# A change to a kernel

A Trainium2 kernel in raw Bass. Each change is traced through the code before it is run; then its result is given, and at the end why.

## The inputs

From the reference program:

~~~python
D_MODEL = 1024
BATCH = 1
SEQ = 1024
DEPTH = 1
CHUNK = 64
Q_BLOCK = 128
MIX_WIDTH = D_MODEL
MLA_HEADS = 4
QK_NOPE_DIM = 128
QK_ROPE_DIM = 64
V_HEAD_DIM = 128
Q_LORA_RANK = 256
KV_LORA_RANK = 128
MLA_WIDTH = MLA_HEADS * V_HEAD_DIM
POOL_WIDTH = MIX_WIDTH - MLA_WIDTH
POOL_WINDOWS = (2, 4, 8, 16)
POOL_GROUPS = len(POOL_WINDOWS)
POOL_GROUP_DIM = POOL_WIDTH // POOL_GROUPS
IN_COLS = Q_LORA_RANK + KV_LORA_RANK + QK_ROPE_DIM + POOL_WIDTH
D_FF = ((8 * D_MODEL + 3 * 256 - 1) // (3 * 256)) * 256
ROPE_THETA = 10000.0
EPS = 1e-6
SM_SCALE = (QK_NOPE_DIM + QK_ROPE_DIM) ** -0.5
N_MOD = 6
kernel_name = "hybrid_mla_pool_adaln_block"
_drawn_inputs = setup_inputs
def setup_inputs(seed: int = 0) -> dict:
    key = jax.random.key(seed)
    ks = jax.random.split(key, 24)
    f32 = jnp.float32
    nrm = lambda k, shape, s: jax.random.normal(k, shape, f32) * s
    gain = lambda k, shape: 1.0 + 0.05 * jax.random.normal(k, shape, f32)
    x = jax.random.normal(ks[0], (BATCH, SEQ, D_MODEL), f32)
    c = jax.random.normal(ks[1], (BATCH, D_MODEL), f32)
    offset = jax.random.randint(ks[2], (BATCH, 1), 0, 8192, dtype=jnp.int32)
    positions = offset + jnp.arange(SEQ, dtype=jnp.int32)[None, :]
    return {
        "x": x,
        "c": c,
        "positions": positions,
        "w_ada": nrm(ks[3], (DEPTH, D_MODEL, N_MOD * D_MODEL), 0.5 * D_MODEL ** -0.5),
        "b_ada": nrm(ks[4], (DEPTH, N_MOD * D_MODEL), 0.02),
        "g_mix": gain(ks[5], (DEPTH, D_MODEL)),
        "w_in": nrm(ks[6], (DEPTH, D_MODEL, IN_COLS), D_MODEL ** -0.5),
        "g_q": gain(ks[7], (DEPTH, Q_LORA_RANK)),
        "g_kv": gain(ks[8], (DEPTH, KV_LORA_RANK)),
        "w_uq": nrm(ks[9], (DEPTH, Q_LORA_RANK, MLA_HEADS, QK_NOPE_DIM + QK_ROPE_DIM), Q_LORA_RANK ** -0.5),
        "w_uk": nrm(ks[10], (DEPTH, KV_LORA_RANK, MLA_HEADS, QK_NOPE_DIM), KV_LORA_RANK ** -0.5),
        "w_uv": nrm(ks[11], (DEPTH, KV_LORA_RANK, MLA_HEADS, V_HEAD_DIM), KV_LORA_RANK ** -0.5),
        "w_pool": nrm(ks[12], (DEPTH, POOL_GROUPS, POOL_GROUP_DIM, POOL_GROUP_DIM), POOL_GROUP_DIM ** -0.5),
        "pool_scale": gain(ks[13], (DEPTH, POOL_WIDTH)),
        "w_o": nrm(ks[14], (DEPTH, MIX_WIDTH, D_MODEL), MIX_WIDTH ** -0.5),
        "g_ffn": gain(ks[15], (DEPTH, D_MODEL)),
        "w_gate": nrm(ks[16], (DEPTH, D_MODEL, D_FF), D_MODEL ** -0.5),
        "w_up": nrm(ks[17], (DEPTH, D_MODEL, D_FF), D_MODEL ** -0.5),
        "w_down": nrm(ks[18], (DEPTH, D_FF, D_MODEL), D_FF ** -0.5),
        "g_final": gain(ks[19], (D_MODEL,)),
    }
def setup_inputs(seed=0):
    import zlib
    import numpy as np
    out = dict(_drawn_inputs(seed))
    spreads = {}
    factors = {'g_mix': 5.294,
     'g_q': 8.0,
     'g_kv': 8.0,
     'w_uk': 2.846,
     'pool_scale': 5.703,
     'g_ffn': 3.862}
    for name, (base, spread) in spreads.items():
        noise = np.random.default_rng([zlib.crc32(name.encode()), seed]).standard_normal(out[name].shape)
        drawn = base * np.exp(spread * noise) if base else spread * noise
        out[name] = __import__('jax').numpy.asarray(drawn.astype(out[name].dtype))
    for name, factor in factors.items():
        out[name] = (out[name] * factor).astype(out[name].dtype)
    return out
~~~

## The kernel

This version passes the check below. Parts that the changes do not touch are left out, as marked.

~~~python
from contextlib import ExitStack
import numpy as np
import concourse.bass as bass
from concourse import mybir
ALU = mybir.AluOpType
ACT = mybir.ActivationFunctionType
AX = mybir.AxisListType
F32 = mybir.dt.float32
F32R = mybir.dt.float32r
BF16 = mybir.dt.bfloat16
I32 = mybir.dt.int32
P = 128
SEQ = 1024
D = 1024
KT = D // P
NT = SEQ // P
HALF = 512
# ... lines 18 to 28 left out
PADW = 16
# ... lines 30 to 42 left out
KB = 1024
# ... lines 44 to 51 left out
def hybrid_block(nc, x, c, positions, w_ada, b_ada, g_mix, w_in, g_q, g_kv, w_uq, w_uk, w_uv,
# ... lines 53 to 57 left out
    def at(name, kb, shape, dt=F32):
        return nc.alloc_sbuf_tensor_at(name, shape, dt, offset=base + int(kb * KB))
# ... lines 60 to 63 left out
    U = at("U", 0, [P, GROUPS, PADW + SEQ])
    UR = at("UR", 0, [P, GROUPS, PADW + SEQ], F32R)
    WIN = at("WIN", 16.25, [P, 2, PADW + SEQ])
    ropeK = at("ropeK", 16.25, [P, 2, NT, 2, RH])
    ropeQ = at("ropeQ", 16.25, [P, 2, HEADS, 2, RH])
    QRD = at("QRD", 18.25, [P, 3, HEADS, 2, ROPE])
    WP = at("WP", 24.5, [P, 2, GROUPS, P], F32R)
    WPraw = at("WPraw", 26.5, [P, GROUPS, P])
    HT = at("HT", 32, [P, 2, KT, SEQ], F32R)
    HTf = at("HTf", 64, [P, KT, SEQ])
    ADA0 = at("ADA0", 32, [P, 4, 4, HALF])
    QRAW = at("QRAW", 32, [P, NT, HEADS, ROPE])
    QN = at("QN", 40, [P, 2, 2, HALF], F32R)
    POOLHI = at("POOLHI", 64, [P, GROUPS, SEQ], F32R)
    QS = at("QS", 64, [P, HEADS, SEQ], F32R)
    WTM = at("WTM", 96, [P, 2, KT, TM], F32R)
    WTMraw = at("WTMraw", 110, [P, KT, TM])
    LT = at("LT", 96, [P, 3, 2, SEQ], F32R)
    PR = at("PR", 96, [P, HEADS, SEQ])
    WUV = at("WUV", 120, [P, 2, HEADS, VD], F32R)
    WUVraw = at("WUVraw", 122, [P, HEADS, VD])
    WU = at("WU", 124, [P, 2, 2, KT, P], F32R)
    WUraw = at("WUraw", 124, [P, 2, 2, KT, P])
    ADAS = at("ADAS", 124, [P, 4, 4, HALF])
    QLhi = at("QLhi", 124, [P, HEADS, SEQ], F32R)
    QLlo = at("QLlo", 156, [P, HEADS, SEQ], F32R)
    ADA1 = at("ADA1", 140, [P, 2, 4, HALF])
    WUQ = at("WUQ", 140, [P, 2, 2, HEADS, NOPE + ROPE], F32R)
    WUQraw = at("WUQraw", 146, [P, 2, HEADS, NOPE + ROPE])
    WUK = at("WUK", 152, [P, 2, HEADS, LAT], F32R)
    WUKraw = at("WUKraw", 152, [P, HEADS, NOPE])
# ... lines 95 to 100 stand in the diff
    COS = at("COS", 192, [P, NT, RH])
    SIN = at("SIN", 193, [P, NT, RH])
    GQ = at("GQ", 194, [P, QR])
    GKV = at("GKV", 195, [P, LAT])
    ROWS = at("ROWS", 195.5, [P, P])
    ANG = at("ANG", 176, [P, NT, RH])
    TURN = at("TURN", 177, [P, NT, RH])
    SHALF = at("SHALF", 178, [P, NT, RH])
    SQUART = at("SQUART", 179, [P, NT, RH])
    SHROW = at("SHROW", 180, [P, 2, HALF])
    QH0 = at("QH0", 124, [P, HEADS, 2, HALF], F32R)
    QL0 = at("QL0", 156, [P, HEADS, 2, HALF], F32R)
    WO0lo = at("WO0lo", 140, [P, KT, HALF], F32R)
    WO0raw = at("WO0raw", 140, [P, KT, HALF])
    WO1hi = at("WO1hi", 96, [P, KT, HALF], F32R)
    WO1_KB = [112 + 2 * k for k in range(6)] + [124, 176]
    WO1lo = [at(f"WO1lo{k}", kb, [P, HALF], F32R) for k, kb in enumerate(WO1_KB)]
    WO1raw = [at(f"WO1raw{k}", kb, [P, HALF]) for k, kb in enumerate(WO1_KB)]
    WOhi = [[(QH0, QL0)[k // 4][:, k % 4, 1, :] for k in range(KT)], [WO1hi[:, k, :] for k in range(KT)]]
    WOlo = [[WO0lo[:, k, :] for k in range(KT)], [WO1lo[k][:] for k in range(KT)]]
    WOraw = [[WO0raw[:, k, :] for k in range(KT)], [WO1raw[k][:] for k in range(KT)]]
    MIX = [at("MIX0", 203.8125, [P, HALF]), at("MIX1", 205.8125, [P, HALF])]
    JUNK2 = at("JUNK2", 180, [P, SEQ])
    XN = at("XN", 184, [P, 2, D])
    MODACC = at("MODACC", 32, [P, 4, 2, HALF])
    MODRING = [at(f"MODRING{i}", kb, [P, HALF]) for i, kb in enumerate((48, 50, 203.8125, 205.8125))]
    HB = at("HB", 128, [P, 2, 3, HK, HALF], F32R)
    HBf = at("HBf", 128, [P, 2, 3, HK, HALF])
    W12 = at("W12", 0, [P, 2, 2, KT, P], F32R)
    W12raw = at("W12raw", 0, [P, 2, 2, KT, P])
    W12first = at("W12first", 136, [P, 2, KT, P])
# ... lines 132 to 144 left out
    RE = [at(f"RE{e}", kb, [P, 2, 2, HALF], F32R) for e, kb in enumerate(RING_KB)]
    REraw = [at(f"REraw{e}", kb, [P, 2, 2, HALF]) for e, kb in enumerate(RING_KB)]
    XD = [at(f"XD{t}", kb, [P, D]) for t, kb in enumerate([56, 60, 80, 84, 88, 92, 24, 28])]
# ... lines 148 to 158 left out
    def small(name, n, dt=F32):
        nonlocal o
        t = at(name, o, [P, n], dt)
        o += (4 * n + 31) // 32 * 32 / KB
# ... lines 163 to 168 left out
    CS = small("CS", KT)
# ... lines 170 to 191 left out
    names = """c_in rows_in pos_in freq_in gq_in gkv_in gt_in wp_in wuv_in wuq_in wuk_in gfin_in out_done
        pool_const act_silu ang_ready sin_ready trig_ready dve_step pool_step
        ss1 rs1 xn1 t1 gt_zero acc_done sh1_rows sh1_out sh1_sum colsum modcols gt_ready rowsT
        hmod h_hi h_ready wtm_hi wtm_ready tm_done tm_out tm_norm kr_ready ckv_hi ckv_ready
        wu_hi wu_ready u_done u_out windowed pooled lt_T lt_hi lt_lo pool_hi pool_lo wp_hi wp_ready pm_done pm_y pm_hi pm_lo
        wuq_hi wuq_ready wukT wuk_hi wuk_ready wuv_hi wuv_ready
        qr_done qr_raw qr_rot qr_dup qr_T qr_hi qr_lo qn_done qn_hi qn_lo ql_done ql_hi ql_lo
        s_done negmax exp_done rsum p_norm p_T pt_hi pt_lo pv_done ol_hi ol_lo op_done y_hi y_lo
        wo_hi wo_ready mix_done mix_gated x_new ss2 rs2 xn2 t2 ev2 h2_hi h2_ready
        t_add x_out0 x_out1 x_out2 w12_in w34_in w_sum w_hi w_ready prod copied c_add silu h_done
        tw_in tw_sum tw_out a11_out a22_out s_out a12_out""".split()
    S = {n: sem(n) for n in names}
    x_in = [sem(f"x_in{t}") for t in range(NT)]
    sc1_in = [sem(f"sc1_in{i}") for i in range(4)]
    sh1_in = [sem(f"sh1_in{i}") for i in range(4)]
    ada_in = [sem(f"ada_in{i}") for i in range(2)]
    wtm_in = [sem(f"wtm_in{i}") for i in range(4)]
    S["wtm0"], S["wtm1"], S["wtm2"] = wtm_in[0], wtm_in[1], wtm_in[2]
    wu_in = [sem(f"wu_in{i}") for i in range(2)]
    wo_in = [sem(f"wo_in{i}") for i in range(4)]
    B = {}
    def counted_on(name, of, so_far):
        S[name], B[name] = S[of], so_far
    counted_on("d_hi", "lt_hi", NT)
    counted_on("d_ready", "lt_lo", NT)
    counted_on("d_tile", "tm_done", NT)
    counted_on("d_copied", "tm_out", NT)
    counted_on("d_add", "tm_norm", NT)
    counted_on("xd_part", "h_ready", NT)
    counted_on("xd_rest", "h_hi", NT)
    counted_on("ss3", "hmod", NT)
    counted_on("rs3", "kr_ready", 1)
    counted_on("xd_gain", "lt_T", NT)
    counted_on("fin", "xn1", NT)
    counted_on("fin_act", "t1", NT)
    counted_on("w12first_in", "wtm0", 16)
    counted_on("w12first_hi", "wp_hi", 1)
    counted_on("w12next_in", "wtm2", 16)
# ... lines 230 to 235 stand in the diff
    ring_in = [(x_in[e], 32) if e < NT else ((sc1_in + sh1_in)[e - NT], 16) for e in range(16)]
    x_d = x.rearrange("b (t p) d -> (b t) p d", p=P)
    out_d = out.rearrange("b (t p) d -> (b t) p d", p=P)
    ada_d = w_ada.rearrange("l (p t) n -> p (l t) n", t=KT)
    win_d = w_in.rearrange("l (k p) n -> p (l k) n", p=P)
    gate_d = w_gate.rearrange("l (k p) n -> p (l k) n", p=P)
    up_d = w_up.rearrange("l (k p) n -> p (l k) n", p=P)
    down_d = w_down.rearrange("l (f p) n -> p (l f) n", p=P)
    xs_d = nc.dram_tensor("x_scratch", (NT, P, D), F32, kind="Internal").ap()
    hs_d = nc.dram_tensor("h_scratch", (7, NC, P, HALF), F32, kind="Internal").ap()
    ts_d = nc.dram_tensor("t_scratch", (4, NC, P, HALF), F32, kind="Internal").ap()
    wo_d = w_o.rearrange("l (k p) n -> p (l k) n", p=P)
    wuq_d = w_uq.rearrange("l (k p) h d -> p (l k) h d", p=P)
    DVE_CHUNKS = (2, 3, 4, 5, 10, 11)
    N_PIECES = 2 * len(DVE_CHUNKS)
# ... lines 251 to 256 stand in the diff
        return ada_d[:, 4 * kh:4 * kh + 4, ch * HALF:(ch + 1) * HALF]
    def flat(ap):
        return ap.rearrange("p a b -> p (a b)")
    def tok(t):
        return slice(t * P, (t + 1) * P)
    def half(i):
        return slice(i * HALF, (i + 1) * HALF)
    BLOCKS = list(range(NT - 1, -1, -1))
    UNITS = [(n_, h, j0) for n_ in range(NT) for h in range(HEADS) for j0 in range(0, BLOCKS[n_] + 1, 4)]
    def units(n_, h):
        return [(q, j0, min(4, BLOCKS[n_] + 1 - j0)) for q, (a, b, j0) in enumerate(UNITS) if (a, b) == (n_, h)]
    def units_done(n_, h):
        return units(n_, h)[-1][0] + 1
    PM_IN_BLOCK = ((), (0,), (1,), (2, 3), (4, 5), (6,), (7,), ())
    GORDER = list(range(GROUPS - 1, -1, -1))
    WO1_ORDER = (0, 4, 1, 5, 2, 6, 3, 7)
    P_ORDER = (1, 2, 6, 5, 7, 3, 4)
    STAGES = [(0, 1), (0, 2), (1, 1), (1, 2)] + [(n, p) for n in range(2) for p in P_ORDER[2:]]
    STAGES += [(n, p) for n in range(2, NC) for p in P_ORDER]
    STAGES = [(n, p, m) for n, p in STAGES for m in range(2)]
    STAGE_AT = {q: z for z, q in enumerate(STAGES)}
    SLOT = {6: 0, 5: 1, 7: 2, 3: 3}
    def after(n, p, m):
        return STAGE_AT[n, p, m] + 1
    def w_of(n, p, part, m, k):
        if p in SLOT:
            return WS[:, SLOT[p], part, m, k, :]
        if p == 4:
            return W22[:, part, m, k, :]
        return (W12next if n == 1 else W12)[:, part, m, k + (HK if p == 2 else 0), :]
    def h_of(p, part, k):
        if p in (4, 6, 7):
            return HB[:, part, {6: 0, 7: 1, 4: 2}[p], k, :]
        return HT[:, part, k + (HK if p in (2, 3) else 0), half(1 if p in (3, 5) else 0)]
    LO_ORDER = [(1, 2, 6, 5, 4, 7, 3), (6, 5, 7, 3, 4)] + [(5, 7, 1, 6, 3, 2, 4)] * (NC - 2)
    HI_ORDER = [(6, 5, 4, 7, 3), (5, 6, 7, 3, 4)] + [(1, 5, 6, 7, 3, 4)] * (NC - 2)
    def count(orders, n, p):
        return sum(len(o_) for o_ in orders[:n]) + orders[n].index(p) + 1
    def w_ready_at(n, p):
        return count(LO_ORDER, n, p)
    def w_hi_at(n, p):
        return count(HI_ORDER, n, 1 if p == 2 else p)
    SUM_AT = [{5: 1, 6: 2, 3: 3, 7: 4}] + [{5: 4 * n + 1, 6: 4 * n + 2, 7: 4 * n + 3, 3: 4 * n + 4} for n in range(1, NC)]
    D_ORDER = (1, 2, 6, 5, 7, 3, 4)
    STEPS = [(p, i) for p in D_ORDER for i in range(NC)]
    N_RING = len(RING_KB)
    HS = {p: z for z, p in enumerate((1, 2, 3, 4, 5, 6, 7))}
    TS = {5: 0, 6: 1, 7: 2, 4: 3}
    D_BASE = {p: 4 if p in (1, 6, 5, 3) else 0 for p in D_ORDER}
    D_BLOCKS = [(p, b) for p in D_ORDER for b in (((0, 3), (3, 11)) if p == D_ORDER[-1] else ((0, 3), (3, 7), (7, 11)))]
    def block_of(s):
        p, i = STEPS[s]
        return next(z for z, (q, (a, b)) in enumerate(D_BLOCKS) if q == p and a <= i < b)
    def tile_done(p, j):
        return 4 * max(z for z, (q, _) in enumerate(D_BLOCKS) if q == p) + j + 1
    def last_step(p):
        return NC * (D_ORDER.index(p) + 1) - 1
    block = enter(nc.Block())
# ... lines 315 to 324 stand in the diff
        def load_sh1(j):
            sp.dma_start(ADAS[:, j], ada_source(j // 2, j % 2)).then_inc(sh1_in[j], 16)
        def load_x(t):
            sp.dma_start(X[:, t, :], x_d[t]).then_inc(x_in[t], 16)
        load_sh1(0)
        load_ada(0)
        for src, r, n in ((b_ada, 0, 48), (g_mix, ROW_MIX, 8), (g_ffn, ROW_FFN, 8), (pool_scale, ROW_POOL, 4)):
            sp.dma_start(ROWS[r:r + n, :], src.rearrange("l (r n) -> (l r) n", n=P)).then_inc(S["rows_in"], 16)
        sp.dma_start(POSI[:], positions.rearrange("b (t p) -> p (b t)", p=P), allow_slow_non_contiguous=True).then_inc(S["pos_in"], 16)
        sp.dma_start(FREQ[:], freqs.partition_broadcast(P)).then_inc(S["freq_in"], 16)
        load_sh1(1)
        load_ada(1)
        load_sh1(2)
        load_ada(2)
        load_sh1(3)
        load_x(0)
        load_ada(3)
        for t in range(1, 4):
            load_x(t)
        for i in range(4):
            sp.dma_start(WTMraw[:, 2 * i:2 * i + 2, :], win_d[:, 2 * i:2 * i + 2, 0:TM]).then_inc(wtm_in[i], 16)
        for t in range(4, NT):
            load_x(t)
        sp.dma_start(GQ[:], g_q.rearrange("l n -> (l n)").partition_broadcast(P)).then_inc(S["gq_in"], 16)
        sp.dma_start(GKV[:], g_kv.rearrange("l n -> (l n)").partition_broadcast(P)).then_inc(S["gkv_in"], 16)
        sp.wait_ge(S["gt_zero"], 1)
        sp.dma_start(GT1[0:1, :], b_ada[:, 2 * D:3 * D]).then_inc(S["gt_in"], 16)
        def load_wu(i):
            g = GORDER[i]
            sp.dma_start(WUraw[:, i % 2, LO], win_d[:, :, TM + g * P:TM + (g + 1) * P]).then_inc(wu_in[i % 2], 16)
        sp.wait_ge(S["sh1_rows"], 1)
        load_wu(0)
        load_wu(1)
        load_ada(4)
        load_ada(5)
        sp.wait_ge(S["t1"], NT)
        sp.dma_start(WPraw[:], w_pool.rearrange("l g c d -> c (l g) d")).then_inc(S["wp_in"], 16)
        load_ada(6)
        load_ada(7)
        sp.wait_ge(S["tm_done"], NT)
        sp.dma_start(WUVraw[:], w_uv.rearrange("l c h v -> c (l h) v")).then_inc(S["wuv_in"], 16)
        sp.wait_ge(S["u_done"], 2)
# ... lines 367 to 373 stand in the diff
        for i in range(4):
            sp.dma_start(WO0raw[:, 2 * i:2 * i + 2, :], wo_d[:, 2 * i:2 * i + 2, half(0)]).then_inc(wo_in[i], 16)
        for q in range(N_MOD):
            if q >= 4:
                sp.wait_ge(S["mod_step"], B["mod_step"] + q - 3)
            ch, t = 6 + q // KT, q % KT
            sp.dma_start(MODRING[q % 4][:], ada_d[:, t, ch * HALF:(ch + 1) * HALF]).then_inc(mod_in[q % 4], 16)
        for n_, tiles in ((4, (7, 6, 3, 2)), (NT, (5, 4))):
            sp.wait_ge(S["pv_done"], n_)
            for t in tiles:
                load_x(t)
        sp.wait_ge(S["op_done"], NT)
        for k in WO1_ORDER:
            sp.dma_start(WOraw[1][k], wo_d[:, k, half(1)]).then_inc(wo_in[k % 4], 16)
        load_x(1)
        load_x(0)
        def load_w12(n):
            for m, src in enumerate((gate_d, up_d)):
                sp.dma_start(W12raw[:, LO, m], src[:, :, n * P:(n + 1) * P]).then_inc(S["w12_in"], 16)
        def load_w34(n):
            for m, src in enumerate((gate_d, up_d)):
                sp.dma_start(W34raw[:, m], src[:, :, (n + NC) * P:(n + NC + 1) * P]).then_inc(S["w34_in"], 16)
        def x_away(t, s):
            sp.wait_ge(S["xn2"], t + 1)
            sp.dma_start(xs_d[t], X[:, t, :]).then_inc(s, 16)
        sp.wait_ge(S["mix_done"], NT)
        for m, src in enumerate((gate_d, up_d)):
            sp.dma_start(W12first[:, m], src[:, :, 0:P]).then_inc(S["w12first_in"], 16)
        for t in range(4):
            x_away(t, S["x_out0"])
        for t in (4, 5):
            x_away(t, S["x_out1"])
        sp.wait_ge(S["x_out1"], 32)
        load_w34(0)
        x_away(6, S["x_out2"])
        sp.wait_ge(S["mix_done"], 2 * NT)
        for m, src in enumerate((gate_d, up_d)):
# ... lines 411 to 523 left out
    def _(pool):
# ... lines 525 to 537 left out
        for t in range(PADW):
# ... lines 539 to 555 left out
        pool.memset(U[:, :, 0:PADW], 0.0)
# ... lines 557 to 566 left out
        pool.memset(WIN[:, :, 0:PADW], 0.0).then_inc(S["kr_ready"], 1)
# ... lines 568 to 574 left out
        for i, g in enumerate(GORDER):
# ... lines 576 to 578 left out
            for s in range(g + 1):
                then(pool.tensor_tensor(dst[:, PADW:], src[:, PADW:], src[:, PADW - 2 ** s:PADW + SEQ - 2 ** s], ALU.add))
# ... lines 581 to 584 left out
            then(pool.tensor_tensor(src[:, PADW:PADW + w], src[:, PADW:PADW + w], INV[:, 0:w], ALU.mult))
            pool.tensor_scalar(src[:, PADW:PADW + w], src[:, PADW:PADW + w], float(w), 0.0, ALU.mult, ALU.add).then_inc(S["windowed"], 1)
# ... lines 587 to 600 left out
        for i, t in enumerate(BLOCKS):
            rotate(i, t)
        pool.wait_ge(S["ql_done"], 2 * HEADS)
        for q in range(N_MOD):
            ch, t = divmod(q, KT)
            acc, buf, cs = MODACC[:, ch, 0, :], MODRING[q % 4][:], CS[:, t:t + 1]
            pool.wait_ge(mod_in[q % 4], 16 * (q // 4 + 2))
            if t == 0:
                pool.tensor_scalar(acc, buf, cs, 0.0, ALU.mult, ALU.add).then_inc(S["mod_step"], 1)
            else:
                then(pool.tensor_scalar(buf, buf, cs, 0.0, ALU.mult, ALU.add))
                pool.tensor_tensor(acc, acc, buf, ALU.add).then_inc(S["mod_step"], 1)
# ... lines 613 to 625 left out
        for m, t in enumerate(BLOCKS):
# ... lines 627 to 680 left out
        pool.wait_ge(S["gt_ready"], 4)
# ... lines 682 to 696 left out
    def _(act):
        act.wait_ge(S["c_in"], 16)
# ... lines 699 to 719 left out
                           accum_out=SS[:, 8 + t:9 + t]).then_inc(S["tm_out"], 1)
            act.wait_ge(S["tm_out"], t + 1)
        squares1(0)
        act.wait_ge(S["sh1_rows"], 1)
        act.activation(SHROW[0:1], PS[0:1, 4:6, :], ACT.Copy).then_inc(S["sh1_out"], 1)
        for t in range(1, 4):
            squares1(t)
        for t in range(NT):
            modulate1(t)
            if t < 4:
                squares1(t + 4)
            if t >= 3:
                tm_out(t - 3)
        for t in range(NT - 3, NT):
            tm_out(t)
        def u_out(i):
            g = GORDER[i]
            for hf in range(2):
                act.wait_ge(S["u_done"], 2 * i + hf + 1)
                act.activation(U[:, g, PADW + hf * HALF:PADW + (hf + 1) * HALF], PS[:, hf, :], ACT.Copy).then_inc(S["u_out"], 1)
        def lt_hi(t):
            act.wait_ge(S["lt_T"], t + 1)
            b = 2 + t % 4
            act.activation(LT[:, :, HI, tok(t)], PS[:, b, 0:3 * P].rearrange("p (k n) -> p k n", k=3), ACT.Copy)
            act.activation(KRT[:, HI, tok(t)], PS[:, b, 3 * P:], ACT.Copy).then_inc(S["lt_hi"], 1)
        def pooled_hi(i):
            g = GORDER[i]
            act.wait_ge(S["pooled"], i + 1)
            act.wait_ge(S["u_done"], 2 * GROUPS)
            act.activation(POOLHI[:, g], U[:, g, PADW:], ACT.Copy).then_inc(S["pool_hi"], 1)
        u_out(0)
# ... lines 751 to 756 stand in the diff
        act.wait_ge(S["wuq_in"], 16)
        act.activation(WUQ[:, HI].rearrange("p k h d -> p (k h d)"), WUQraw[:].rearrange("p k h d -> p (k h d)"),
                       ACT.Copy).then_inc(S["wuq_hi"], 1)
        u_out(3)
        act.wait_ge(S["wukT"], 1)
        act.activation(WUK[:, HI].rearrange("p h c -> p (h c)"), PS[:, 6, :], ACT.Copy).then_inc(S["wuk_hi"], 1)
        for i, t in enumerate(BLOCKS):
            act.wait_ge(S["qr_done"], i + 1)
            act.activation(QRAW[:, t].rearrange("p h d -> p (h d)"), PS[:, 2 + i % 2, 0:HEADS * ROPE], ACT.Copy).then_inc(S["qr_raw"], 1)
            if i % 2 == 1:
                pooled_hi(i // 2)
        def pm_y(m):
            g, hf = GORDER[m // 2], m % 2
            act.wait_ge(S["pm_done"], m + 1)
            act.activation(HTf[:, 4 + g, half(hf)], PS[:, m % 2, :], ACT.Copy,
                           scale=COLS[:, ROW_POOL + g:ROW_POOL + g + 1]).then_inc(S["pm_y"], 1)
        def ql_hi(i):
            hf, h = 1 - i // 4, i % 4
            act.wait_ge(S["ql_done"], i + 1)
            act.activation(QLhi[:, h, half(hf)], PS[:, 6 + i % 2, :], ACT.Copy).then_inc(S["ql_hi"], 1)
        def qr_twice(i):
            act.wait_ge(S["qr_rot"], i + 1)
            act.activation(QRD[:, i % 3, :, 1], QRD[:, i % 3, :, 0], ACT.Copy).then_inc(S["qr_dup"], 1)
        for m in range(8):
            pm_y(m)
            if m in (3, 5, 7):
                qr_twice((m - 3) // 2)
        for i, t in enumerate(BLOCKS):
            act.wait_ge(S["qn_done"], i + 1)
            if i >= 2:
                act.wait_ge(S["ql_done"], i - 1)
# ... lines 788 to 1000 left out
        def d_copy(p, dst):
            for j in range(4):
                act.wait_ge(S["d_tile"], B["d_tile"] + tile_done(p, j))
                if p == 6 and j == 0:
                    act.wait_ge(S["acc_done"], N_PIECES)
# ... lines 1006 to 1030 left out
            act.wait_ge(S["rs3"], B["rs3"] + 2 + j)
            act.wait_ge(S["xd_gain"], B["xd_gain"] + j + 1)
            act.activation(XD[4 + j][:, half(1)], XD[4 + j][:, half(1)], ACT.Copy, scale=RS3[:, 4 + j:5 + j]).then_inc(S["fin_act"], 1)
    @block.vector
    def _(dve):
        steps = 0
        def then(ins):
            nonlocal steps
            steps += 1
            ins.then_inc(S["dve_step"], 1)
            dve.wait_ge(S["dve_step"], steps)
        def inverse_root(res, ss, cols, width, done):
            v, r, rt, ri = VAR[:, 0:cols], RS[:, 0:cols], RT[:, 0:cols], RI[:, 0:cols]
            if res is not None:
                r = res
            then(dve.tensor_scalar(v, ss, 1.0 / width, EPS, ALU.mult, ALU.add))
            if cols == 1:
                dve.tensor_scalar(VHALF[:], v, -0.5, None, ALU.mult)
            then(dve.tensor_scalar(ri, v.bitcast(I32), 1, None, ALU.logical_shift_right))
            then(dve.tensor_scalar(r.bitcast(I32), ri, -1.0, RSQRT_MAGIC, ALU.mult, ALU.add))
            for step in range(3):
                if cols == 1:
                    then(dve.tensor_scalar(rt, r, r, VHALF[:], ALU.mult, ALU.mult))
                else:
                    then(dve.tensor_tensor(rt, r, r, ALU.mult))
                    then(dve.scalar_tensor_tensor(rt, rt, -0.5, v, ALU.mult, ALU.mult))
                ins = dve.scalar_tensor_tensor(r, rt, 1.5, r, ALU.add, ALU.mult)
                if step < 2:
                    then(ins)
            ins.then_inc(done, 1)
        def accumulate(j):
# ... lines 1062 to 1067 stand in the diff
                dve.wait_ge(S["gt_in"], 16 if ch < 6 else 32)
                acc = (GT1 if ch < 6 else GT2)[:, half(ch % 2)]
            else:
                acc = ACC[:, ch % 2]
                if kh == 0 and o_ >= 2:
# ... lines 1073 to 1082 stand in the diff
            dve.wait_ge(S["acc_done"], j + 1)
        def xn1(t):
            dve.tensor_scalar(X[:, t, :], X[:, t, :], RS[:, t:t + 1], None, ALU.mult).then_inc(S["xn1"], 1)
        def lo(out_, full, hi, ready):
            dve.tensor_tensor(out_, full, hi.bitcast(F32), ALU.subtract).then_inc(ready, 1)
        dve.wait_ge(S["act_silu"], 1)
        accumulate(0)
        dve.wait_ge(S["pos_in"], 16)
        dve.wait_ge(S["freq_in"], 16)
        then(dve.tensor_copy(POSF[:], POSI[:]))
        for t in range(NT):
            ins = dve.tensor_scalar(ANG[:, t, :], FREQ[:], POSF[:, t:t + 1], None, ALU.mult)
        then(ins)
        for turns in (4096.0, 1.0):
            then(dve.tensor_scalar(TURN[:], ANG[:], float(1 / (2 * np.pi * turns)), ROUND_MAGIC, ALU.mult, ALU.add))
            then(dve.tensor_scalar(TURN[:], TURN[:], -ROUND_MAGIC, None, ALU.add))
            for part in two_pi_parts():
                ins = dve.scalar_tensor_tensor(ANG[:], TURN[:], -part * turns, ANG[:], ALU.mult, ALU.add)
                then(ins)
        dve.sem_inc(S["ang_ready"], 1)
        for j in range(1, 4):
            accumulate(j)
        dve.wait_ge(S["rowsT"], 1)
        dve.tensor_copy(COLS[:], PS[:, 6, 0:N_ROWS])
        def roots1(t0):
            dve.wait_ge(S["ss1"], t0 + 2)
            inverse_root(RS[:, t0:t0 + 2], SS[:, t0:t0 + 2], 2, D, S["rs1"])
            dve.wait_ge(S["rs1"], t0 // 2 + 1)
            xn1(t0)
            xn1(t0 + 1)
        def h_lo(t):
# ... lines 1114 to 1131 left out
                roots1(t + 3)
        def wu_lo(g):
            dve.wait_ge(S["wu_hi"], g + 1)
            lo(flat(WU[:, g % 2, LO]), flat(WUraw[:, g % 2, LO]), flat(WU[:, g % 2, HI]), S["wu_ready"])
        def gate(n_):
            dve.wait_ge(S["colsum"], (3, 4, 9, 10)[n_])
            gt = GT1 if n_ < 2 else GT2
            dve.tensor_copy(gt[:, half(n_ % 2)], PS[:, 6 + n_ % 2 if n_ < 2 else n_ % 2, :]).then_inc(S["gt_ready"], 1)
        wu_lo(0)
        wu_lo(1)
        accumulate(4)
        accumulate(5)
        dve.wait_ge(S["sin_ready"], 1)
        then(dve.tensor_tensor(COS[:], SHALF[:], SHALF[:], ALU.mult))
        then(dve.tensor_scalar(COS[:], COS[:], -2.0, 1.0, ALU.mult, ALU.add))
        then(dve.tensor_tensor(SIN[:], SQUART[:], SQUART[:], ALU.mult))
        then(dve.tensor_scalar(SIN[:], SIN[:], -4.0, 2.0, ALU.mult, ALU.add))
        dve.tensor_tensor(SIN[:], SIN[:], SHALF[:], ALU.mult).then_inc(S["trig_ready"], 1)
        dve.wait_ge(S["tm_out"], NT)
        inverse_root(None, SS[:, 0:8], 8, QR, S["rs1"])
        dve.wait_ge(S["rs1"], 5)
        dve.wait_ge(S["gq_in"], 16)
        dve.wait_ge(S["gkv_in"], 16)
        for t in range(NT):
            ins = dve.scalar_tensor_tensor(TMO[:, t, 0:QR], TMO[:, t, 0:QR], RS[:, t:t + 1], GQ[:], ALU.mult, ALU.mult)
        then(ins)
        inverse_root(None, SS[:, 8:16], 8, LAT, S["rs1"])
        dve.wait_ge(S["rs1"], 6)
        for t in range(NT):
            dve.scalar_tensor_tensor(TMO[:, t, QR:QR + LAT], TMO[:, t, QR:QR + LAT], RS[:, t:t + 1], GKV[:],
                                     ALU.mult, ALU.mult).then_inc(S["tm_norm"], 1)
# ... lines 1163 to 1168 stand in the diff
            dve.tensor_tensor(LT[:, :, LO, tok(t)], PS[:, b, 0:3 * P].rearrange("p (k n) -> p k n", k=3),
                              LT[:, :, HI, tok(t)].bitcast(F32), ALU.subtract)
            lo(KRT[:, LO, tok(t)], PS[:, b, 3 * P:], KRT[:, HI, tok(t)], S["lt_lo"])
        def pooled(i):
            g = GORDER[i]
            dve.wait_ge(S["windowed"], i + 1)
            sums = WIN[:, (0, 1, 0, 1)[g], PADW:]
            dve.scalar_tensor_tensor(U[:, g, PADW:], sums, 1.0 / 2 ** (g + 1), U[:, g, PADW:],
                                     ALU.mult, ALU.subtract).then_inc(S["pooled"], 1)
        lt_lo(0)
# ... lines 1179 to 1202 stand in the diff
            lo(UR[:, g, PADW:], U[:, g, PADW:], POOLHI[:, g], S["pool_lo"])
        pool_lo(0)
        pool_lo(1)
        pooled(3)
        dve.wait_ge(S["wuk_hi"], 1)
# ... lines 1208 to 1213 stand in the diff
            lo(HT[:, LO, 4 + g, half(hf)], HTf[:, 4 + g, half(hf)], HT[:, HI, 4 + g, half(hf)], S["pm_lo"])
        def ql_lo(i):
            hf, h = 1 - i // 4, i % 4
            dve.wait_ge(S["ql_hi"], i + 1)
            lo(QLlo[:, h, half(hf)], PS[:, 6 + i % 2, :], QLhi[:, h, half(hf)], S["ql_lo"])
        for i, t in enumerate(BLOCKS):
            dve.wait_ge(S["qn_hi"], i + 1)
            lo(QN[:, i % 2, LO], PS[:, 4 + i % 2, :], QN[:, i % 2, HI], S["qn_lo"])
            if i >= 1:
                ql_lo(i - 1)
            dve.wait_ge(S["qr_hi"], i + 1)
            lo(QS[ROPE:P, :, tok(t)], PS[ROPE:P, 2 + i % 2, :].rearrange("p (h n) -> p h n", h=HEADS),
               QS[ROPE:P, :, tok(t)], S["qr_lo"])
        def row_max(n_, h):
            m = 4 * n_ + h
            dve.wait_ge(S["s_done"], m + 1)
            sl = 2 * (h % 2)
            then(dve.tensor_reduce(NEGM[:, m:m + 1], flat(PS[:, sl:sl + 2, :])[:, 0:(BLOCKS[n_] + 1) * P], AX.X, ALU.max))
            dve.tensor_scalar(NEGM[:, m:m + 1], NEGM[:, m:m + 1], -SCALE, None, ALU.mult).then_inc(S["negmax"], 1)
        def inv_sum(m):
            if m < 0:
                return
            dve.wait_ge(S["exp_done"], m + 1)
            dve.reciprocal(RSUM[:, m:m + 1], SUM[:, m:m + 1]).then_inc(S["rsum"], 1)
        def turned_lo(n_, h):
            for q, j0, nj in units(n_, h):
                dve.wait_ge(S["pt_hi"], q + 1)
                dve.tensor_tensor(PT[:, LO, j0:j0 + nj, h, :],
                                  PS[:, 4 + q % 2, 0:nj * P].rearrange("p (j n) -> p j n", j=nj),
                                  PT[:, HI, j0:j0 + nj, h, :].bitcast(F32), ALU.subtract).then_inc(S["pt_lo"], 1)
        def latent_lo(n_):
# ... lines 1245 to 1302 left out
        HALVES1 = (slice(HALF, HALF + 2 * P), slice(HALF + 2 * P, SEQ))
# ... lines 1304 to 1504 left out
        for z in range(N_RING, len(STEPS)):
            d_lo(z)
            if z in (17, 19, 24, 27):
                accumulate({17: 8, 19: 9, 24: 10, 27: 11}[z])
            if z == last_step(2) + 12:
                d_sum(2, DP1, 0)
            if z == last_step(5) + 8:
                gate(2)
                gate(3)
# ... lines 1514 to 1538 left out
    def _(pe):
        def product(ps, terms):
            terms = list(terms)
            for n_, (l, r) in enumerate(terms):
# ... lines 1543 to 1545 left out
        def col_sum(o_):
            ch = DVE_CHUNKS[o_]
            pe.wait_ge(S["acc_done"], 2 * o_ + 2)
            if ch in (4, 5, 10, 11):
                gt, bank = (GT1, 6 + ch % 2) if ch < 6 else (GT2, ch % 2)
                if ch == 4:
                    pe.wait_ge(S["modcols"], 1)
                pe.matmul(PS[:, bank, :], ONES[:], gt[:, half(ch % 2)], start=True, stop=True).then_inc(S["colsum"], 1)
                return
            col = 4 * ch
            for j in range(4):
                ins = pe.matmul(PS[:, 7, col + j:col + j + 1], ACC[:, ch % 2, j * P:(j + 1) * P], ONES[:, 0:1], start=True, stop=True)
            ins.then_inc(S["colsum"], 1)
# ... lines 1559 to 1567 left out
        col_sum(0)
# ... lines 1569 to 1572 left out
        col_sum(1)
# ... lines 1574 to 1582 left out
        for t in range(NT):
            if t < NT - 2:
                turn_x1(t + 2)
            pe.wait_ge(S["h_ready"], t + 1)
            if t >= 2:
                pe.wait_ge(S["tm_out"], t - 1)
            for k in range(KT):
                if t == 0 and k % 2 == 0:
                    pe.wait_ge(S["wtm_ready"], k // 2 + 1)
                for p, (a, b) in enumerate(PASSES):
                    ins = pe.matmul(PS[:, 4 + t % 2, 0:TM], HT[:, a, k, tok(t)], WTM[:, b, k, :],
                                    start=(k == 0 and p == 0), stop=(k == KT - 1 and p == 2))
            ins.then_inc(S["tm_done"], 1)
        def pool_group(i):
            pe.wait_ge(S["wu_ready"], i + 1)
            for hf in range(2):
                if i >= 1:
                    pe.wait_ge(S["u_out"], 2 * i - 1 + hf)
                product(PS[:, hf, :], [(WU[:, i % 2, a, k, :], HT[:, b, k, half(hf)]) for k in range(KT) for a, b in PASSES]
                        ).then_inc(S["u_done"], 1)
        def turn_latents(t):
            pe.wait_ge(S["tm_norm"], NT)
            pe.wait_ge(S["kr_ready"], 1)
            if t >= 4:
                pe.wait_ge(S["lt_lo"], t - 3)
            for i, c0 in enumerate((0, P, QR, QR + LAT)):
                ins = pe.transpose(PS[:, 2 + t % 4, i * P:(i + 1) * P], TMO[:, t, c0:c0 + P], IDENT[:])
            ins.then_inc(S["lt_T"], 1)
        pool_group(0)
        pool_group(1)
        for t in range(4):
            turn_latents(t)
# ... lines 1615 to 1625 stand in the diff
        pe.wait_ge(S["wuq_ready"], 1)
        pe.wait_ge(S["lt_lo"], NT)
        for i, t in enumerate(BLOCKS):
            if i >= 2:
                pe.wait_ge(S["qr_raw"], i - 1)
            product(PS[:, 2 + i % 2, 0:HEADS * ROPE].rearrange("p (h d) -> p h d", h=HEADS),
                    [(LT[:, k, a, tok(t)], WUQ[:, b, k, :, NOPE:]) for k in range(2) for a, b in PASSES]).then_inc(S["qr_done"], 1)
        pe.wait_ge(S["wp_ready"], 1)
        pe.wait_ge(S["u_out"], 2 * GROUPS)
        pool_parts = {HI: POOLHI, LO: UR}
        for m in range(2 * GROUPS):
            g, hf = GORDER[m // 2], m % 2
            pe.wait_ge(S["pool_lo"], m // 2 + 1)
            if m >= 2:
                pe.wait_ge(S["pm_y"], m - 1)
            product(PS[:, m % 2, :], [(WP[:, a, g, :], POOLHI[:, g, half(hf)] if b == HI else UR[:, g, PADW + hf * HALF:PADW + (hf + 1) * HALF])
                                      for a, b in PASSES]).then_inc(S["pm_done"], 1)
        def q_nope(i):
            hf, h = 1 - i // 4, i % 4
            if i == 0:
                pe.wait_ge(S["wuk_ready"], 1)
            if i >= 2:
                pe.wait_ge(S["qn_lo"], i - 1)
            product(PS[:, 4 + i % 2, :], [(WUQ[:, a, k, h, 0:NOPE], LT[:, k, b, half(hf)]) for k in range(2) for a, b in PASSES]
                    ).then_inc(S["qn_done"], 1)
# ... lines 1651 to 1656 stand in the diff
        def turn_rope(i):
            pe.wait_ge(S["qr_dup"], i + 1)
            pe.wait_ge(S["qr_raw"], NT)
            if i >= 2:
                pe.wait_ge(S["qr_lo"], i - 1)
# ... lines 1662 to 1667 stand in the diff
                q_latent(i - 1)
            turn_rope(i)
        QL = (QLhi, QLlo)
        def scores(n_, h):
            b = BLOCKS[n_]
            m = 4 * n_ + h
            if m == 0:
                pe.wait_ge(S["ql_lo"], 4)
                pe.wait_ge(S["qr_lo"], 4)
                pe.wait_ge(S["pm_y"], 8)
            elif m == 1:
                pe.wait_ge(S["qr_lo"], NT)
            elif m == 16:
                pe.wait_ge(S["ql_lo"], 8)
            if m >= 2:
                pe.wait_ge(S["exp_done"], m - 1)
            for c0 in range(0, b + 1, 4):
                nk = min(4, b + 1 - c0)
                ks = slice(c0 * P, (c0 + nk) * P)
                bank = PS[:, 2 * (h % 2) + c0 // 4, 0:nk * P]
                q = tok(b)
                terms = [(QL[a_][:, h, q], LT[:, 2, b_, ks]) for a_, b_ in PASSES]
                terms += [(QS[:, h, q], KRT[:, a_, ks]) for a_ in (HI, LO)]
                diag = c0 + nk == b + 1
                for z, (l, r) in enumerate(terms):
                    ins = pe.matmul(bank, l, r, start=(z == 0), stop=(z == 4 and not diag))
                if diag:
                    ins = pe.matmul(bank[:, (nk - 1) * P:nk * P], MASKQ[:], MASKK[:], start=False, stop=True)
            ins.then_inc(S["s_done"], 1)
        def turn_p(n_, h):
            pe.wait_ge(S["p_norm"], 4 * n_ + h + 1)
# ... lines 1699 to 1771 left out
        def stage(n, p, m):
# ... lines 1773 to 1802 left out
            for z, (l, r) in enumerate(terms):
# ... lines 1804 to 1811 left out
        for b_, (p, (a0, a1)) in enumerate(D_BLOCKS):
            if (p, a0) == (5, 3):
                pe.wait_ge(S["d_add"], B["d_add"] + 4)
                col_sum(4)
                col_sum(5)
            for j in range(4):
                if a0 == 0:
# ... lines 1819 to 1828 left out
                    if p == 7 and j < 2:
                        pe.wait_ge(S["gt_ready"], 4)
                for i in range(a0, a1):
# ... lines 1832 to 1834 left out
                    for x_, (a, b) in enumerate(PASSES):
# ... lines 1836 to 1843 left out
def kernel(**inputs):
# ... lines 1845 to 1855 left out
    args.append(nc.dram_tensor("out", (1, SEQ, D), F32, kind="ExternalOutput").ap())
# ... lines 1857 to 1859 left out
~~~

## The check

Each version is built for the chip and then run in the instruction-level simulator with its race detector on. The run must end, and the outputs must be finite and agree with the reference within bounds. A version can fail by a data race, a semaphore race, a deadlock, NaN or inf, wrong values, a read of memory that it has not written, or a refusal by the build. The simulator fills memory that was never written with NaN and refuses most reads of bytes that still belong to an earlier tile. The race detector takes semaphore waits and drains, with what follows from them, as order. Queue order serves between TensorE's matmuls and transposes, except in the row-tile case below; on another engine it does not order a compute instruction's write after an earlier compute instruction's read, whatever the distance. It also counts as data races, when nothing orders them, two engines on one PSUM bank and 32-partition quadrant, reads included; two matmuls from different row tiles of one tiling mode into one bank and quadrant; and two Pool instructions in which different Q7 cores both read or both write the same 16 partitions, the cores being counted from each operand's start partition. A wait on an engine's compute instruction covers its earlier compute instructions. Most reads of SBUF or PSUM bytes last written under another tensor's name are refused, padding included.

## Change 1, to the kernel above

~~~diff
--- before.py
+++ after.py
@@ -95,6 +95,8 @@
     TMO = at("TMO", 156, [P, NT, TMW])
     JUNK = at("JUNK", 188, [P, SEQ])
     ACC = at("ACC", 172, [P, 2, HALF])
+    GTP6 = at("GTP6", 0, [P, 4, HALF])
+    GTP7 = [at("GTP7a", 172, [P, 2, HALF]), at("GTP7b", 203.8125, [P, 2, HALF])]
     OL = at("OL", 172, [P, 2, HALF], F32R)
     CKV = at("CKV", 176, [P, 2, NT, LAT], F32R)
     KRT = at("KRT", 184, [P, 2, SEQ], F32R)
@@ -230,6 +232,7 @@
     counted_on("w12next_hi", "wuv_hi", 1)
     counted_on("w12next_ready", "wp_ready", 1)
     counted_on("xd_in", "wtm1", 16)
+    counted_on("gt7_in", "c_in", 16)
     counted_on("mod_step", "windowed", GROUPS)
     mod_in = [wtm_in[3], S["wuv_in"], S["wuq_in"], S["wuk_in"]]
     N_MOD = 4 * KT
@@ -251,6 +254,8 @@
     def ada_piece(j):
         if j < 4:
             return ADA0[:, j], sc1_in[j], 16
+        if j == 6:
+            return GTP6[:], ada_in[0], 32
         ring = ADA1 if j < 8 else ADA3
         return ring[:, j % 2], ada_in[j % 2], 16 * ((j - 4) // 2 + 1)
     def ada_source(ch, kh):
@@ -315,10 +320,15 @@
     @block.sync
     def _(sp):
         def load_ada(j):
+            if j == 7:
+                for i in range(2):
+                    sp.dma_start(GTP7[i][:], ada_d[:, 4 + 2 * i:6 + 2 * i, DVE_CHUNKS[3] * HALF:(DVE_CHUNKS[3] + 1) * HALF]
+                                 ).then_inc(S["gt7_in"], 16)
+                return
             buf, s, _ = ada_piece(j)
             if j == 4:
                 sp.wait_ge(S["sh1_rows"], 1)
-            if j >= 4:
+            if j >= 8:
                 sp.wait_ge(S["acc_done"], j - 1)
             sp.dma_start(buf, ada_source(DVE_CHUNKS[j // 2], j % 2)).then_inc(s, 16)
         sp.dma_start(CT[:], c.rearrange("b (p t) -> p (b t)", t=KT)).then_inc(S["c_in"], 16)
@@ -367,7 +377,7 @@
         load_wu(2)
         sp.wait_ge(S["u_done"], 4)
         load_wu(3)
-        sp.wait_ge(S["acc_done"], 8)
+        sp.wait_ge(S["acc_done"], 6)
         sp.dma_start(WUQraw[:], wuq_d).then_inc(S["wuq_in"], 16)
         sp.dma_start(WUKraw[:], w_uk.rearrange("l c h d -> c (l h) d")).then_inc(S["wuk_in"], 16)
         sp.wait_ge(S["ql_done"], 8)
@@ -751,6 +761,7 @@
         u_out(1)
         for t in range(4):
             lt_hi(t)
+        act.wait_ge(S["acc_done"], 7)
         u_out(2)
         for t in range(4, NT):
             lt_hi(t)
@@ -1062,6 +1073,8 @@
             buf, s, v = ada_piece(j)
             o_, kh = divmod(j, 2)
             ch = DVE_CHUNKS[o_]
+            if j == 7:
+                s, v = S["gt7_in"], B["gt7_in"] + 32
             dve.wait_ge(s, v)
             gate_sum = ch in (4, 5, 10, 11)
             if gate_sum:
@@ -1073,10 +1086,11 @@
                     dve.wait_ge(S["colsum"], o_ - 1)
             for t in range(4):
                 cs = CS[:, 4 * kh + t:4 * kh + t + 1]
+                row = GTP7[t // 2][:, t % 2, :] if j == 7 else buf[:, t, :]
                 if not gate_sum and kh == 0 and t == 0:
-                    ins = dve.tensor_scalar(acc, buf[:, t, :], cs, None, ALU.mult)
+                    ins = dve.tensor_scalar(acc, row, cs, None, ALU.mult)
                 else:
-                    ins = dve.scalar_tensor_tensor(acc, buf[:, t, :], cs, acc, ALU.mult, ALU.add)
+                    ins = dve.scalar_tensor_tensor(acc, row, cs, acc, ALU.mult, ALU.add)
                 if t < 3:
                     then(ins)
             ins.then_inc(S["acc_done"], 1)
@@ -1163,6 +1177,7 @@
         wu_lo(2)
         dve.wait_ge(S["ckv_hi"], 1)
         lo(CKV[:, LO], TMO[:, :, QR:QR + LAT], CKV[:, HI], S["ckv_ready"])
+        accumulate(6)
         def lt_lo(t):
             dve.wait_ge(S["lt_hi"], t + 1)
             b = 2 + t % 4
@@ -1179,24 +1194,21 @@
         lt_lo(1)
         lt_lo(2)
         lt_lo(3)
-        accumulate(6)
         wu_lo(3)
         dve.wait_ge(S["wp_hi"], 1)
         lo(flat(WP[:, LO]), flat(WPraw[:]), flat(WP[:, HI]), S["wp_ready"])
         dve.wait_ge(S["wuv_hi"], 1)
         lo(flat(WUV[:, LO]), flat(WUVraw[:]), flat(WUV[:, HI]), S["wuv_ready"])
-        accumulate(7)
         pooled(0)
         for t in range(4, NT):
             lt_lo(t)
             if t == 5:
                 pooled(1)
-        gate(0)
-        gate(1)
         dve.wait_ge(S["wuq_hi"], 1)
         lo(WUQ[:, LO].rearrange("p k h d -> p (k h d)"), WUQraw[:].rearrange("p k h d -> p (k h d)"),
            WUQ[:, HI].rearrange("p k h d -> p (k h d)"), S["wuq_ready"])
         pooled(2)
+        accumulate(7)
         def pool_lo(i):
             g = GORDER[i]
             dve.wait_ge(S["pool_hi"], i + 1)
@@ -1208,6 +1220,8 @@
         lo(WUK[:, LO].rearrange("p h c -> p (h c)"), PS[:, 6, :], WUK[:, HI].rearrange("p h c -> p (h c)"), S["wuk_ready"])
         pool_lo(2)
         pool_lo(3)
+        gate(0)
+        gate(1)
         def pm_lo(m):
             g, hf = GORDER[m // 2], m % 2
             dve.wait_ge(S["pm_hi"], m + 1)
@@ -1615,11 +1629,8 @@
         pool_group(2)
         for t in range(4, NT):
             turn_latents(t)
-        col_sum(2)
-        col_sum(3)
         pool_group(3)
         pe.wait_ge(S["wuk_in"], 16)
-        pe.wait_ge(S["gt_ready"], 2)
         for h in range(HEADS):
             ins = pe.transpose(PS[:, 6, h * P:(h + 1) * P], WUKraw[:, h, :], IDENT[:])
         ins.then_inc(S["wukT"], 1)
@@ -1651,6 +1662,8 @@
         def q_latent(i):
             h = i % 4
             pe.wait_ge(S["qn_lo"], i + 1)
+            if i < 2:
+                pe.wait_ge(S["gt_ready"], 2 - i)
             if i >= 2:
                 pe.wait_ge(S["ql_lo"], i - 1)
             product(PS[:, 6 + i % 2, :], [(WUK[:, a, h, :], QN[:, i % 2, b, :]) for a, b in PASSES]).then_inc(S["ql_done"], 1)
@@ -1662,6 +1675,9 @@
             for h in range(HEADS):
                 ins = pe.transpose(PS[:, 2 + i % 2, h * P:(h + 1) * P], QRD[:, i % 3, h].rearrange("p a d -> p (a d)"), IDENT[:])
             ins.then_inc(S["qr_T"], 1)
+        pe.wait_ge(S["wuk_ready"], 1)
+        col_sum(2)
+        col_sum(3)
         for i in range(NT):
             q_nope(i)
             if i >= 1:
~~~

### Trace

1. The diff, in order.
- Layout: adds `GTP6` at KiB 0 (8 KiB, bytes 0 to 8191), `GTP7a` at 172 and `GTP7b` at 203.8125 (4 KiB each).
- Semaphores: `gt7_in` counts on `c_in` from 16. `ada_piece(6)` becomes `GTP6`, `ada_in[0]`, 32.
- `load_ada`: j=7 becomes two DMAs on `gt7_in`. The `acc_done` wait now holds only for j >= 8, so j = 4, 5, 6 lose theirs.
- SP: the wait before WUQ/WUK drops from `acc_done` 8 to 6.
- Act: `u_out(2)` gains a wait on `acc_done` 7.
- `accumulate`: j=7 takes its rows from `GTP7` and waits on `gt7_in`.
- DVE: `accumulate(6)` moves before `lt_lo(0)`, `accumulate(7)` after `pooled(2)`, and the gates after `pool_lo(3)`.
- PE: `col_sum(2)` and `col_sum(3)` move after the `wuk_ready` wait. The `gt_ready` 2 wait is replaced by waits in `q_latent` (banks 6 and 7).

2. Loads 4 and 5 without `acc_done`. ADA1 is 140 to 156 KiB. It overlaps ADAS (124 to 156) in slots 2 and 3. `sp.wait_ge(S["sh1_rows"], 1)` stands before them, and that result follows the ADAS sums. ADA0 at 32 to 64 is elsewhere. Each half of ADA1 is now loaded once, so no ring reuse needs the removed wait.

3. WUQraw is at 146 to 152 and WUKraw at 152 to 154, with WUQ starting at 140. Pieces 4 and 5 in ADA1 are read by `accumulate(4)` and `(5)`, and `acc_done` >= 6 covers both. Pieces 6 and 7 no longer lie there. The lowered wait is right.

4. GTP7. `GTP7a` covers ACC, last read by `col_sum(1)`. In PE's program `col_sum(1)` precedes the tile loop. SP issues load 7 after `t1` >= NT; the increment of `t1` is left out, but the remaining `turn_x1` calls stand after `col_sum(1)` on PE. For `GTP7b`, the MODRING and MIX users come much later: the ring is filled after `ql_done` 8. `q_latent(0)` waits `gt_ready` 2, and both gates follow `accumulate(7)` on DVE, so those bytes are consumed. `c_in` reaches 16 + 32 = 48, and `B["gt7_in"] + 32` = 48 agrees.

5. Does GTP6 share bytes with live data? U has GROUPS = 4 rows of (16 + 1024) * 4 = 4160 bytes. Group 0 is 0 to 4159, group 1 is 4160 to 8319, group 2 starts at 8320. GTP6 covers group 0 and nearly all of group 1. The bodies are written by `u_out(2)` (g=1) and `u_out(3)` (g=0), both behind the new wait on `acc_done` 7. That protects columns PADW onward.

6. The pads are another matter. Pool executes `pool.memset(U[:, :, 0:PADW], 0.0)`, which writes bytes 0 to 63 and 4160 to 4223 among others. Both ranges are inside GTP6. The window loop reads `src[:, PADW - 2 ** s:PADW + SEQ - 2 ** s]`, so those zeros are what it needs for every group. Does anything rewrite them after the GTP6 load? `u_out` writes from PADW on, and no printed line clears the pads again.

7. Could the memset be ordered after `accumulate(6)`? It precedes `pool.memset(WIN...).then_inc(S["kr_ready"], 1)` on Pool. PE's `turn_latents(0)` waits `kr_ready`, Act's `lt_hi` waits `lt_T`, and DVE's `lt_lo(0)` waits `lt_hi`. In the passing version `accumulate(6)` came after `lt_lo(3)`. A Pool wait for `acc_done` 7 before the memset would therefore have deadlocked that version, and no Pool line is changed. The memset is not ordered after the read of GTP6.

8. Could it be ordered before the DMA? SP's waits before load 6 are `gt_zero`, `sh1_rows` and `t1` >= NT. None is shown to follow from the U memset. Pool's own waits before it are in lines left out. If nothing orders them, two writers touch bytes 0 to 63 and 4160 to 4223 without order. If the memset were ordered first, the DMA would leave `w_ada` values in the pads, and Pool's window read would meet bytes last written under GTP6. Either way this fails.

9. Semaphore `ada_in[0]`. Load 4 gives 0 to 16, load 6 gives 16 to 32. `accumulate(4)` waits for 16. Load 6 formerly waited `acc_done` 5, which followed that wait. Now only `t1` >= NT stands between the loads, while `accumulate(4)` comes after the h loop and `wu_lo(1)`. The Trainium skill's DMA page says that two DMAs in flight on one semaphore can satisfy a wait with a mixture of their engine increments, and that the same queue gives no completion order. Nothing on SP waits for load 4 to finish before load 6 is issued. This is a semaphore race too.

10. The moved column sums. `col_sum(2)` writes bank 6 after `wuk_ready`, which follows DVE's last read of bank 6 for WUK; the transposes there no longer need the gates. `col_sum(3)` writes bank 7. `gate(0)` waits `colsum` 3 and `gate(1)` waits 4. `q_latent(0)` (bank 6) waits `gt_ready` 2 and `q_latent(1)` (bank 7) waits 1, already passed. PE reaches the sums after the `pm_done` products, whose `pool_lo(3)` precedes the gates on DVE. PE's `col_sum(3)` needs `acc_done` 8, which precedes `pool_lo(0)` on DVE. No cycle appears here.

11. The new Act wait. `u_out(2)` needs `accumulate(6)`, which needs `ckv_hi`, load 6 and `gt_in`. DVE reaches it before `lt_lo(0)`, while Act has only done `lt_hi(0)` to `(3)`, which need `lt_T` 4 and no `lt_lo`. There is no deadlock from the printed lines.

12. Weighing. Two faults stand: the pads of U under GTP6, and the shared count on `ada_in[0]`. Load 6 moves 1 MiB and posts its increments only after its bytes land, several microseconds after `t1`. The small Pool memset can run as soon as X is dead there, so its conflict with the DMA's data should be met before the semaphore increment or the DVE wait. The order in time is not fully fixed by printed lines, so the semaphore race is the close second. The forecast is an unordered pair of writes on the pad bytes.

Verdict before the run: it fails with a data race (chance of passing: 4 in 100).

### Result

The version failed with a semaphore race.

~~~text
SemaphoreRace: DVE (I-3389) waits for semaphore $244 ada_in0 >= 16, which can be met by SP (I-262) (incremented it to 16) and also by SP (I-266) (incremented it to 32): on hardware the wait may pass after either.
~~~

## Trying a fix

Step 9 found this: I-3389 is `accumulate(4)`'s wait; I-262 and I-266 are loads 4 and 6. SP must await 16 before load 6. Related slip: load 7 left `ada_in[1]`, so pieces 9 and 11 need 32 and 48. Steps 6 to 8's pads need late clearing.

~~~diff
--- before.py
+++ after.py
@@ -258,5 +258,5 @@
             return GTP6[:], ada_in[0], 32
         ring = ADA1 if j < 8 else ADA3
-        return ring[:, j % 2], ada_in[j % 2], 16 * ((j - 4) // 2 + 1)
+        return ring[:, j % 2], ada_in[j % 2], 16 * ((j - 4) // 2 + (0 if j in (9, 11) else 1))
     def ada_source(ch, kh):
         return ada_d[:, 4 * kh:4 * kh + 4, ch * HALF:(ch + 1) * HALF]
@@ -329,4 +329,6 @@
             if j == 4:
                 sp.wait_ge(S["sh1_rows"], 1)
+            if j == 6:
+                sp.wait_ge(s, 16)
             if j >= 8:
                 sp.wait_ge(S["acc_done"], j - 1)
@@ -564,5 +566,5 @@
         pool.wait_ge(S["tm_out"], NT)
         pool.wait_ge(S["trig_ready"], 1)
-        pool.memset(U[:, :, 0:PADW], 0.0)
+        pool.memset(U[:, 2:GROUPS, 0:PADW], 0.0)
         keys = TMO[:, :, QR + LAT:TM].rearrange("p t (a d) -> p t a d", a=2)
         for table, trig in ((0, COS), (1, SIN)):
@@ -587,4 +589,7 @@
             u = U[:, g]
             src, dst = u, WIN[:, 0]
+            if g < 2:
+                pool.wait_ge(S["acc_done"], 7)
+                then(pool.memset(U[:, g, 0:PADW], 0.0))
             for s in range(g + 1):
                 then(pool.tensor_tensor(dst[:, PADW:], src[:, PADW:], src[:, PADW - 2 ** s:PADW + SEQ - 2 ** s], ALU.add))
~~~

Load 6 now follows the count that `accumulate(4)` awaits, and pieces 9 and 11 wait for counts their own loads reach. Pads 0 and 1 are cleared after GTP6 is read and before their windows; Pool probably already waits for `u_out` there, so no cycle is expected. The remaining risks are left-out users of the bytes under GTP6 or GTP7b and left-out Pool lines. Chance of passing: 77 in 100.

The patched version passed the check.

The run confirms the three mends together, in the simulator and not on a chip. None was tested alone, so the need for the pad clearing and for the counts of pieces 9 and 11 rests on the code and not on a run. The patch cures the race. It gives up the overlap of loads 4 and 6: SP holds load 6, and all it issues later, until load 4 lands. A semaphore of its own for load 6 would also do. "Pool probably already waits" is a guess at left-out lines.

## Why change 1 failed

For a wait for at least a count, an increment that it does not count is safe when it is ordered after the wait, or after the increments that the wait counted. Before the change, load 6 waited for `acc_done` >= 5, which `accumulate(4)` reaches only after its own wait. Narrowing `if j >= 4` to `if j >= 8` removed that order.

A chip can be harmed too. The Trainium skill's DMA page says that when two DMAs in flight share a semaphore, the later one's early engine increments can fill the earlier wait. `accumulate(4)` could then read ADA1 before all of piece 4 has landed. That needs the two loads to overlap in time, and it was not run.

The trace in hindsight. Step 9 found the fault, but step 12 ranked it below the pads with "its conflict with the DMA's data should be met before the semaphore increment". Its sentence that the memset "can run as soon as X is dead there" is false. The context lines of the patch show that Pool waits for `tm_out` >= NT and `trig_ready` >= 1 before the memset, and DVE raises `trig_ready` only after `accumulate(4)` and `accumulate(5)`. The memset, and with it any conflict on the pads, therefore comes after `accumulate(4)`'s wait. The semaphore race concerns that wait itself and should have led. Those two waits do not cover load 6, so the unordered pad writes of step 8 remain a fault of the change.

The patched version orders the clearing of these pads behind `accumulate(6)` and mends the race at once, so no run isolated the pad fault.

No step recounted `ada_in[1]` after load 7 left it. Piece 9 still waited for 16 * ((9 - 4) // 2 + 1) = 48, while loads 5 and 9 give only 32, and load 11 waits for `acc_done` >= 10, which needs `accumulate(9)`. That is a deadlock behind the reported race, also not run alone; it takes the later loads to go through `load_ada`, whose calls from 8 on stand in left-out lines.

To carry over. When a wait before a DMA is dropped, check that the DMA's increment is still ordered after each earlier wait on the same semaphore that does not count it, or after the increments which that wait counts. When a DMA leaves a shared semaphore, recount every later wait value on it.
